# A change to a kernel

A Trainium2 kernel in Tile. Each change is traced through the code before it is run; then its result is given, and at the end why.

## The inputs

From the reference program:

~~~python
D_MODEL = 1024
BATCH = 1
SEQ = 512
DEPTH = 2
MEM_LEN = 256
BLOCK_Q = 128
H_A = 8
DH_A = 64
DC_A = 128
H_IDX = 8
DH_IDX = 64
TOPK_MAX = 256
H_SB = 8
DH_SB = 64
C_CONV = 512
CONV_W = 3
W_A = H_A * DH_A
W_SB = H_SB * DH_SB
W_BRANCH = 512
N_BRANCH = 3
H_X = 4
DH_X = 128
D_FF = 2816
N_BUCKETS = 32
MAX_DISTANCE = 128
DN_ALPHA = (2 * DEPTH) ** 0.25
DN_BETA = (8 * DEPTH) ** -0.25
LN_EPS = 1e-5
N_LN = 4
SPLITS = (W_A, DC_A, H_IDX * DH_IDX, DH_IDX, H_IDX, W_SB, W_SB, W_SB,
          C_CONV, C_CONV, C_CONV, D_MODEL, D_MODEL, D_MODEL)
P_TOTAL = sum(SPLITS)
kernel_name = "hybrid_dsa_stickbreak_shortconv_gated"
_drawn_inputs = setup_inputs
def setup_inputs(seed: int = 0) -> dict:
    key = jax.random.key(seed)
    ks = jax.random.split(key, 20)
    n = jax.random.normal
    f32 = jnp.float32
    return {
        "x": n(ks[0], (BATCH, SEQ, D_MODEL), f32),
        "mem": n(ks[1], (BATCH, MEM_LEN, D_MODEL), f32),
        "ln_g": 1.0 + 0.01 * n(ks[2], (DEPTH, N_LN, D_MODEL), f32),
        "ln_b": 0.01 * n(ks[3], (DEPTH, N_LN, D_MODEL), f32),
        "ffn_w_in": n(ks[4], (DEPTH, 2, D_MODEL, 2 * D_FF), f32) * D_MODEL ** -0.5,
        "ffn_w_out": n(ks[5], (DEPTH, 2, D_FF, D_MODEL), f32) * (D_FF ** -0.5 * DN_BETA),
        "w_mix_in": n(ks[6], (DEPTH, D_MODEL, P_TOTAL), f32) * D_MODEL ** -0.5,
        "b_gate": 0.01 * n(ks[7], (DEPTH, N_BRANCH, D_MODEL), f32),
        "kv_norm_g": 1.0 + 0.01 * n(ks[8], (DEPTH, DC_A), f32),
        "w_uk": n(ks[9], (DEPTH, H_A, DH_A, DC_A), f32) * DH_A ** -0.5,
        "w_uv": n(ks[10], (DEPTH, H_A, DC_A, DH_A), f32) * DC_A ** -0.5,
        "conv_w": n(ks[11], (DEPTH, CONV_W, C_CONV), f32) * CONV_W ** -0.5,
        "w_branch": n(ks[12], (DEPTH, N_BRANCH, W_BRANCH, D_MODEL), f32) * W_BRANCH ** -0.5,
        "w_mix_out": n(ks[13], (DEPTH, D_MODEL, D_MODEL), f32) * (D_MODEL ** -0.5 * DN_BETA),
        "xa_wq": n(ks[14], (DEPTH, D_MODEL, H_X * DH_X), f32) * D_MODEL ** -0.5,
        "xa_wkv": n(ks[15], (DEPTH, D_MODEL, 2 * H_X * DH_X), f32) * D_MODEL ** -0.5,
        "xa_wo": n(ks[16], (DEPTH, H_X * DH_X, D_MODEL), f32) * ((H_X * DH_X) ** -0.5 * DN_BETA),
        "rel_bias": 0.1 * n(ks[17], (N_BUCKETS, H_A), f32),
    }
def setup_inputs(seed=0):
    import zlib
    import numpy as np
    out = dict(_drawn_inputs(seed))
    spreads = {}
    factors = {'b_gate': 8.0, 'kv_norm_g': 8.0, 'rel_bias': 8.0}
    for name, (base, spread) in spreads.items():
        noise = np.random.default_rng([zlib.crc32(name.encode()), seed]).standard_normal(out[name].shape)
        drawn = base * np.exp(spread * noise) if base else spread * noise
        out[name] = __import__('jax').numpy.asarray(drawn.astype(out[name].dtype))
    for name, factor in factors.items():
        out[name] = (out[name] * factor).astype(out[name].dtype)
    return out
~~~

## The kernel

This version passes the check below.

~~~python
import math
from contextlib import ExitStack
import concourse.bass as bass
import concourse.tile as tile
from concourse import mybir
from concourse._compat import with_exitstack
F32 = mybir.dt.float32
F32R = mybir.dt.float32r
AF = mybir.ActivationFunctionType
OP = mybir.AluOpType
AX = mybir.AxisListType
DEPTH, S, D, M = 2, 512, 1024, 256
DFF = 2816
NJ = DFF // 128
NT = S // 128
KD = D // 128
H = 8
HX = 4
EPS = 1e-5
ALPHA = (2 * DEPTH) ** 0.25
IDX_SCALE = (8 ** -0.5) * (64 ** -0.5)
TOPK = 128
FAR = 1e30
LOW = 1e38
TAKEN = -3e38
CUT = -2e38
SKEW = 384
WARM = 16
@with_exitstack
def trunk_kernel(ctx: ExitStack, tc: tile.TileContext, x_in, xt_in, mem_in, ln_g, ln_b, ffn_in, ffn_out,
                 mix_in, b_gate, kv_g, w_u, conv_w, branch, mix_out, xa_q, xa_k, xa_v, xa_o,
                 rel_bias, onehot, out):
    nc = tc.nc
    V, A, G, PE = nc.vector, nc.scalar, nc.gpsimd, nc.tensor
    consts = ctx.enter_context(tc.tile_pool(name="consts", bufs=1))
    big = ctx.enter_context(tc.tile_pool(name="big", bufs=1))
    wp = ctx.enter_context(tc.tile_pool(name="wp", bufs=1))
    ar = ctx.enter_context(tc.tile_pool(name="ar", bufs=1))
    small = ctx.enter_context(tc.tile_pool(name="small", bufs=8))
    psum = ctx.enter_context(tc.tile_pool(name="psum", bufs=1, space=bass.MemoryType.PSUM))
    dram = ctx.enter_context(tc.tile_pool(name="dram", bufs=1, space=bass.MemoryType.DRAM))
    NBUF = {"A": 28, "B": 12, "C": 8, "D": 6, "T": 4, "G": 3}
    NBANK = {"Z": 2, "O": 2, "X": 2, "P": 2}
    def sb(tag, dt=F32, shape=(128, 512)):
        return ar.tile(list(shape), dt, name=f"a{tag}", tag=tag, bufs=NBUF[tag])
    def pair(tag, shape=(128, 512)):
        return sb(tag, F32R, shape), sb(tag, F32R, shape)
    def bank(tag, shape=(128, 512)):
        return psum.tile(list(shape), F32, name=f"p{tag}", tag=tag, bufs=NBANK[tag])
    def sm(n=1, tag="s1"):
        return small.tile([128, n], F32, name=tag, tag=tag, bufs=8 if tag in ("mx", "sums", "m8") else 4)
    def f(ap):
        return ap.bitcast(F32)
    def mm3(o, lhs, rhs, start, stop, late_rhs=False):
        lh, ll = lhs
        rh, rl = rhs
        PE.matmul(o, lh, rh, start=start, stop=False)
        if late_rhs:
            PE.matmul(o, ll, rh, start=False, stop=False)
            PE.matmul(o, lh, rl, start=False, stop=stop)
        else:
            PE.matmul(o, lh, rl, start=False, stop=False)
            PE.matmul(o, ll, rh, start=False, stop=stop)
    def split(dst, src):
        h, l = dst
        A.copy(h, src)
        V.tensor_sub(l, src, f(h))
    def cut(hl, *idx):
        return tuple(t[idx] for t in hl)
    def wst():
        return wp.tile([128, 1024], F32, name="wst", tag="wst", bufs=2)
    def score_tile():
        return big.tile([128, 1152], F32, name="scores", tag="scores")
    def load_unit(src, spare=False):
        st = score_tile()[:, :1024] if spare else wst()
        nc.sync.dma_start(st, src)
        return st
    def unit_pieces(src, n):
        st = wst()
        hl = [wp.tile([128, 1024], F32R, name=t, tag=t, bufs=4) for t in ("wh", "wl")]
        for i in range(n):
            c = (slice(None), slice(i * 1024 // n, (i + 1) * 1024 // n))
            nc.sync.dma_start(st[c], src[c])
            split(cut(hl, *c), st[c])
            yield hl
    def unit(src, ahead=3000):
        with tc.high_priority(offset=ahead):
            st = load_unit(src)
            h = wp.tile([128, 1024], F32R, name="wh", tag="wh", bufs=4)
            l = wp.tile([128, 1024], F32R, name="wl", tag="wl", bufs=4)
            A.copy(h, st)
            V.tensor_sub(l, st, f(h))
        return h, l
    ident = consts.tile([128, 128], F32, name="ident")
    G.memset(ident, 0.0)
    G.affine_select(out=ident, in_=ident, pattern=[[-1, 128]], compare_op=OP.not_equal, fill=1.0,
                    base=0, channel_multiplier=1)
    lowmask = consts.tile([128, 128], F32, name="lowmask")
    G.memset(lowmask, 0.0)
    G.affine_select(out=lowmask, in_=lowmask, pattern=[[-1, 128]], compare_op=OP.is_ge, fill=LOW,
                    base=0, channel_multiplier=1)
    neghalf = consts.tile([128, 4], F32, name="neghalf")
    G.memset(neghalf, -0.5)
    bg = consts.tile([128, DEPTH, 3, KD], F32, name="bg")
    cw = consts.tile([128, DEPTH, 3, 4], F32, name="cw")
    kvg = consts.tile([128, DEPTH, 128], F32, name="kvg")
    def load_tables():
        nc.gpsimd.dma_start(bg, b_gate)
        G.tensor_scalar(bg, bg, 0.5, None, op0=OP.mult)
        nc.gpsimd.dma_start(cw, conv_w)
        nc.gpsimd.dma_start(kvg, bass.AP(tensor=kv_g.tensor, offset=kv_g.offset,
                                         ap=[[0, 128], [128, DEPTH], [1, 128]]))
    X = {}
    def load_x():
        for tb in range(NT):
            for hf in range(2):
                X[tb, hf] = sb("A")
                nc.scalar.dma_start(X[tb, hf], x_in[tb * 128:(tb + 1) * 128, hf * 512:(hf + 1) * 512])
    xT = {}
    def new_xT():
        xT["h"] = big.tile([128, KD, S], F32R, name="xTh", tag="xTh")
        xT["l"] = big.tile([128, KD, S], F32R, name="xTl", tag="xTl")
    xr = {}
    def build_xT(tb, tag="X", raw=False):
        for c2 in range(2):
            p = bank(tag, (128, 4, 128))
            for i in range(4):
                PE.transpose(p[:, i, :], X[tb, c2][:, i * 128:(i + 1) * 128], ident)
            s = (slice(None), slice(4 * c2, 4 * c2 + 4), slice(tb * 128, (tb + 1) * 128))
            split((xT["h"][s], xT["l"][s]), p)
            for kp in (2 * c2, 2 * c2 + 1) if raw else ():
                if tb % 2 == 0:
                    xr[tb // 2, kp] = sb("A", shape=(128, 2, 256))
                A.copy(xr[tb // 2, kp][:, :, tb % 2 * 128:tb % 2 * 128 + 128], p[:, kp % 2 * 2:kp % 2 * 2 + 2, :])
    def proj(ps, w, t0=0, n=S):
        for k in range(KD):
            mm3(ps[:, t0:t0 + n], cut(w, slice(None), slice(k * 128, (k + 1) * 128)),
                (xT["h"][:, k, t0:t0 + n], xT["l"][:, k, t0:t0 + n]), k == 0, k == KD - 1)
    def proj_first(blocks):
        for t0 in (0, 256):
            for ps, w in blocks:
                proj(ps, w, t0, 256)
    vdr = dram.tile([H, 128, SKEW], F32, name="vdr")
    vrow = dram.tile([H, SKEW], F32, name="vrow")
    def bias_rows():
        oh = sb("T")[:32, :SKEW]
        nc.gpsimd.dma_start(oh, onehot)
        ohr = sb("T", F32R)[:32, :SKEW]
        V.tensor_copy(ohr, oh)
        rb = sb("T")[:32, :128]
        G.memset(rb, 0.0)
        nc.gpsimd.dma_start(rb[:, :H], rel_bias)
        rbs = cut(pair("G"), slice(0, 32), slice(0, 128))
        split(rbs, rb)
        p = bank("X")
        for i in range(2):
            PE.matmul(p[:, :SKEW], rbs[i], ohr, start=i == 0, stop=i == 1)
        t = sb("T")
        A.copy(t[:H, :SKEW], p[:H, :SKEW])
        far = sm(1, "far")
        V.tensor_copy(far[:H], t[:H, 0:1])
        V.tensor_scalar(t[:H, :SKEW], t[:H, :SKEW], far[:H], -1.0, op0=OP.subtract, op1=OP.mult)
        nc.gpsimd.dma_start(vrow, t[:H, :SKEW])
        nc.gpsimd.dma_start(vdr, vrow[:, None, :].to_broadcast([H, 128, SKEW]))
    def ln_load(l, i):
        gb = []
        for src in (ln_g, ln_b):
            for hf in range(2):
                t = sb("T")
                nc.scalar.dma_start(t, bass.AP(tensor=src.tensor, offset=src.offset + (l * 4 + i) * D + hf * 512,
                                               ap=[[0, 128], [1, 512]]))
                gb.append(t)
        return gb
    def resid(tb, hf, ps, coef, st):
        V.scalar_tensor_tensor(X[tb, hf], ps, coef, X[tb, hf], op0=OP.mult, op1=OP.add)
        V.bn_stats(st[:, hf, :], X[tb, hf])
    def layer_norm(tb, st, gb, final, tag="X", raw=False):
        mv = sm(2, "mv")
        V.bn_aggr(mv, st)
        rs = sm(1, "rs")
        V.tensor_scalar(rs, mv[:, 1:2], EPS / (ALPHA * ALPHA), None, op0=OP.add)
        G.tensor_tensor(rs, rs, neghalf[:, :1], op=OP.pow)
        for hf in range(2):
            c = slice(hf * 512, (hf + 1) * 512)
            V.scalar_tensor_tensor(X[tb, hf], X[tb, hf], mv[:, 0:1], gb[hf], op0=OP.subtract, op1=OP.mult)
            V.scalar_tensor_tensor(X[tb, hf], X[tb, hf], rs, gb[2 + hf], op0=OP.mult, op1=OP.add)
            if final:
                nc.scalar.dma_start(out[tb * 128:(tb + 1) * 128, c], X[tb, hf])
        if not final:
            build_xT(tb, tag, raw)
    def out_blocks(lhs, src, coef, l, i):
        nu = len(lhs) // 2
        gb = ln_load(l, i)
        new_xT()
        ws = [[unit(src(hf, u)) for u in range(nu)] for hf in range(2)]
        for tb in range(NT):
            st = small.tile([128, 2, 6], F32, name="st", tag="st", bufs=6)
            for hf in range(2):
                acc = bank("PZOX"[tb])
                for j in range(2 * nu):
                    mm3(acc, cut(lhs[j], slice(None), slice(tb * 128, (tb + 1) * 128)),
                        cut(ws[hf][j // 2], slice(None), slice(j % 2 * 512, (j % 2 + 1) * 512)),
                        j == 0, j == 2 * nu - 1)
                resid(tb, hf, acc, coef, st)
            layer_norm(tb, st, gb, False, "XPOX"[tb], True)
    def out_product(n, lhs_of, src, coef, l, i, hold, final=False, raw=False):
        lhs = []
        nu = n // 2
        sts = [small.tile([128, 2, 6], F32, name="st", tag="st", bufs=6) for _ in range(NT)]
        def step(acc, tb, u, w):
            for i2 in range(2):
                j = 2 * u + i2
                mm3(acc, cut(lhs[j], slice(None), slice(tb * 128, (tb + 1) * 128)),
                    cut(w, slice(None), slice(i2 * 512, (i2 + 1) * 512)), j == 0, j == n - 1)
        for hf in range(2):
            if hf == 1:
                gb = ln_load(l, i)
            accs = [bank("ZZOO"[tb]) for tb in range(NT)]
            held = []
            for u in range(nu):
                w = unit(src(hf, u))
                if hf == 0:
                    lhs += [lhs_of(2 * u), lhs_of(2 * u + 1)]
                if hf == 1 and u >= nu - hold:
                    held.append((u, w))
                    continue
                for tb in range(NT):
                    step(accs[tb], tb, u, w)
            if hf == 1 and not final:
                new_xT()
            for tb in range(NT):
                for u, w in held:
                    step(accs[tb], tb, u, w)
                resid(tb, hf, accs[tb], coef, sts[tb])
                if hf == 1:
                    layer_norm(tb, sts[tb], gb, final, "PXXX"[tb], raw)
    def token_sums():
        T = [[pair("B" if i < 3 else "CD"[kp], (128, 2, 256)) for kp in range(2)] for i in range(4)]
        t = [[sb("A", shape=(128, 2, 256)) for _ in range(2)] for _ in range(4)]
        for i in range(4):
            for kp in range(2):
                x11, x12, x21, x22 = xr[0, kp], xr[1, kp], xr[0, 2 + kp], xr[1, 2 + kp]
                if i == 0:
                    V.tensor_sub(t[0][kp], x11, x12)
                elif i == 1:
                    V.scalar_tensor_tensor(t[1][kp], t[0][kp], -1.0, x22, op0=OP.mult, op1=OP.subtract)
                elif i == 2:
                    V.tensor_sub(t[2][kp], x22, x12)
                else:
                    V.scalar_tensor_tensor(t[3][kp], t[1][kp], -1.0, x21, op0=OP.mult, op1=OP.subtract)
                split(T[i][kp], t[i][kp])
        xr.clear()
        return T
    def weight_sums(src_a, src_b, n):
        with tc.high_priority(offset=3000):
            lo, hi = (slice(None), slice(0, 512)), (slice(None), slice(512, 1024))
            a = load_unit(src_a, 2 * n % 3 == 2)
            b = load_unit(src_b, (2 * n + 1) % 3 == 2)
            b1 = b[hi]
            wa, s12, s34 = ([wp.tile([128, 1024], F32R, name=t, tag=t, bufs=4) for t in ("wh", "wl")]
                            for _ in range(3))
            split(wa, a)
            s1, s3 = sb("T"), sb("T")
            V.tensor_add(s1, b[lo], b[hi])
            V.tensor_add(s3, a[lo], b[lo])
            s2, s4 = sb("T"), sb("T")
            V.tensor_add(s2, s1, a[lo])
            split(cut(s12, *hi), s2)
            split(cut(s12, *lo), s1)
            split(cut(s34, *lo), s3)
            V.tensor_add(s4, a[hi], s2)
            split(cut(s34, *hi), s4)
            w22 = pair("D")
            split(w22, b1)
        return {"11": cut(wa, *lo), "12": cut(wa, *hi), "22": w22, "s1": cut(s12, *lo), "s2": cut(s12, *hi),
                "s3": cut(s34, *lo), "s4": cut(s34, *hi)}
    def glu(j, pa, pb, gT):
        t = sb("G")
        A.activation(t, pa, AF.Silu)
        gT.append(sb("A" if j < 20 else "C"))
        V.tensor_mul(gT[j], pb, t)
    def ffn(l, k, final=False, pre=None):
        gT = []
        first = []
        for j in range(2):
            for ab in range(2):
                first.append((bank("PZ"[j]), pre.pop(0) if pre else unit(ffn_in[l, k, j, ab])))
        T = token_sums()
        proj_first(first)
        for j in range(2):
            glu(j, first[2 * j][0], first[2 * j + 1][0], gT)
        def plain(j, tag):
            ps = []
            for ab in range(2):
                w = unit(ffn_in[l, k, j, ab])
                ps.append(bank(tag))
                proj(ps[-1], w)
            glu(j, ps[0], ps[1], gT)
        def product(o, w, rhs):
            for kb in range(4):
                mm3(o, cut(w, slice(None), slice(kb * 128, kb * 128 + 128)), rhs(kb),
                    kb == 0, kb == 3)
        def quadrant(kh, th):
            return lambda kb: tuple(xT[c][:, 4 * kh + kb, th * 256:th * 256 + 256] for c in "hl")
        def token_sum(i):
            return lambda kb: cut(T[i][kb // 2], slice(None), kb % 2, slice(None))
        plain(2, "P")
        for j in range(3, NJ - 1):
            w = weight_sums(ffn_in[l, k, j, 0], ffn_in[l, k, j, 1], j)
            p1, p26, p57, p34 = (bank(t, (128, 2, 256)) for t in "PXZO")
            s, t1, t2, t3 = (sb(t, shape=(128, 2, 256)) for t in "CGCG")
            product(p1[:, 0, :], w["11"], quadrant(0, 0))
            A.copy(s[:, 0, :], p1[:, 0, :])
            product(p26[:, 1, :], w["s2"], token_sum(1))
            product(p26[:, 0, :], w["12"], quadrant(1, 0))
            V.tensor_add(t1, p26, s[:, 0:1, :].to_broadcast([128, 2, 256]))
            A.activation(t1[:, 0, :], t1[:, 0, :], AF.Silu)
            product(p57[:, 0, :], w["s1"], token_sum(0))
            product(p57[:, 1, :], w["s3"], token_sum(2))
            V.tensor_add(t2, p57, t1[:, 1:2, :].to_broadcast([128, 2, 256]))
            V.tensor_add(s[:, 1, :], p57[:, 0, :], t2[:, 1, :])
            product(p34[:, 0, :], w["s4"], quadrant(1, 1))
            product(p34[:, 1, :], w["22"], token_sum(3))
            V.tensor_add(t3, p34, t2)
            A.activation(t3[:, 0, :], t3[:, 0, :], AF.Silu)
            gT.append(sb("A" if j < 20 else "C"))
            V.scalar_tensor_tensor(gT[j][:, :256], t3[:, 1, :], -1.0, t1[:, 0, :], op0=OP.mult, op1=OP.mult)
            V.scalar_tensor_tensor(gT[j][:, 256:], s[:, 1, :], -1.0, t3[:, 0, :], op0=OP.mult, op1=OP.mult)
            if l == 0 and k == 0 and j == 6:
                load_x()
        plain(NJ - 1, "X")
        if l == 0 and k == 0:
            with tc.issue_after(behind.ins):
                bias_rows()
        def parts(j):
            with tc.high_priority(offset=400):
                hl = pair("B" if j < 6 else "C" if j < 9 else "D" if j < 12 else "A")
                split(hl, gT[j])
            return hl
        out_product(NJ, parts, lambda hf, u: ffn_out[l, k, hf, u], 0.5 / ALPHA, l, 3 * k, 4, final,
                    k == 1 and not final)
    xsp = dram.tile([NT, 2, 128, 512], F32, name="xsp")
    def pack_q(tag, ps, t0=0, scale=None):
        out = []
        for hp in range(2):
            t = sb(tag, F32R)
            r, o = slice(hp * 64, hp * 64 + 64), slice(64 - hp * 64, 128 - hp * 64)
            if scale is None:
                A.copy(t[r, t0:], ps[r, t0:])
                V.tensor_sub(t[o, t0:], ps[r, t0:], f(t[r, t0:]))
            else:
                A.activation(t[r, t0:], ps[r, t0:], AF.Copy, scale=scale)
                V.scalar_tensor_tensor(t[o, t0:], ps[r, t0:], scale, f(t[r, t0:]), op0=OP.mult, op1=OP.subtract)
            out.append(t)
        return out
    def pack_k(pk):
        kd = [sb("B", F32R) for _ in range(2)]
        kl = []
        for hp in range(2):
            r = slice(hp * 64, hp * 64 + 64)
            for o in (hp, 1 - hp):
                A.copy(kd[hp][o * 64:o * 64 + 64, :], pk[r, :])
            kl.append(low_rows("B", pk, kd[hp], hp))
        return kd, kl
    def pack_v(pv):
        vr = sb("G")
        A.copy(vr, pv)
        pt = bank("X", (128, 4, 128))
        for b in range(4):
            PE.transpose(pt[:, b, :], vr[:, b * 128:(b + 1) * 128], ident)
        vt = []
        for hp in range(2):
            t = sb("B", F32R, (128, 4, 128))
            r, o = slice(hp * 64, hp * 64 + 64), slice(64 - hp * 64, 128 - hp * 64)
            A.copy(t[:, :, r], pt[:, :, r])
            V.tensor_sub(t[:, :, o], pt[:, :, r], f(t[:, :, r]))
            vt.append(t)
        return vt
    def head_values(vt, y, hp, pT, tag):
        r, o = slice(hp * 64, hp * 64 + 64), slice(64 - hp * 64, 128 - hp * 64)
        po = bank("O")
        for kb in range(4):
            for i in range(2):
                PE.matmul(po[:, kb * 128:], vt[hp][:, kb, :], pT[kb][i], start=kb == 0 and i == 0,
                          stop=kb == 3 and i == 1)
        t = sb(tag)
        A.copy(t[r, :], po[o, :])
        V.tensor_add(t[r, :], po[r, :], t[r, :])
        split(cut(y, r, slice(None)), t[r, :])
    def low_rows(tag, src, high, hp):
        t = sb(tag, F32R)
        r, o = slice(hp * 64, hp * 64 + 64), slice(64 - hp * 64, 128 - hp * 64)
        G.memset(f(t[o, :]), 0.0)
        V.tensor_sub(t[r, :], src[r, :], f(high[r, :]))
        return t
    def dot64(o, q, kd, kl, c0, W):
        PE.matmul(o, q[:, c0:c0 + 128], kd[:, :W], start=True, stop=False)
        PE.matmul(o, q[:, c0:c0 + 128], kl[:, :W], start=False, stop=True)
    def transposed(P):
        out = {}
        for group in ((0,), (1, 3), (2,)):
            pt = bank("X")
            n = 0
            for kb in group:
                out[kb] = slice(n, n + (4 - kb) * 128)
                for qb in range(kb, 4):
                    PE.transpose(pt[:, n:n + 128], P[qb][:, kb * 128:(kb + 1) * 128], ident)
                    n += 128
            pT = pair("D")
            split(cut(pT, slice(None), slice(0, n)), pt[:, :n])
            for kb in group:
                out[kb] = cut(pT, slice(None), out[kb])
        return out
    def mixer(l):
        for tb in range(NT):
            for hf in range(2):
                nc.scalar.dma_start(xsp[tb, hf], X[tb, hf])
                del X[tb, hf]
        def block(i, t0=0):
            w = unit(mix_in[l, i])
            ps = bank("P")
            proj(ps, w, t0, S - t0)
            return ps
        first = [(bank(t), unit(mix_in[l, i])) for t, i in (("P", 0), ("P", 1), ("Z", 6), ("Z", 7))]
        proj_first(first)
        yc, ya, yb, acc = [], [], [], {}
        def conv_in(pcc, pch):
            c = sb("G")
            A.copy(c, pcc)
            z = small.tile([128, S + 4], F32, name="zc", tag="zc", bufs=1)
            G.memset(z[:, :2], 0.0)
            V.tensor_mul(z[:, 2:S + 2], pch, c)
            return z
        def conv(j):
            z = z0 if j == 0 else conv_in(block(6 + 3 * j), block(7 + 3 * j))
            y = sb("G")
            A.activation(y, z[:, 2:S + 2], AF.Copy, scale=cw[:, l, 2, j:j + 1])
            V.scalar_tensor_tensor(y, z[:, 1:S + 1], cw[:, l, 1, j:j + 1], y, op0=OP.mult, op1=OP.add)
            V.scalar_tensor_tensor(y, z[:, 0:S], cw[:, l, 0, j:j + 1], y, op0=OP.mult, op1=OP.add)
            pcb = block(8 + 3 * j)
            V.tensor_mul(y, pcb, y)
            yc.append(pair("A"))
            split(yc[j], y)
        z0 = conv_in(first[2][0], first[3][0])
        raw = sb("T")
        A.copy(raw, first[0][0])
        pt = bank("X", (128, 4, 128))
        for b in range(4):
            PE.transpose(pt[:, b, :], raw[:, b * 128:(b + 1) * 128], ident)
        cn = sb("T", shape=(128, 4, 128))
        ss = sm(4, "ss")
        for b in range(4):
            A.activation(cn[:, b, :], pt[:, b, :], AF.Square, accum_out=ss[:, b:b + 1])
        rk = sm(4, "rk")
        G.tensor_scalar(rk, ss, 1.0 / 128, EPS, op0=OP.mult, op1=OP.add)
        G.tensor_tensor(rk, rk, neghalf, op=OP.pow)
        for b in range(4):
            V.scalar_tensor_tensor(cn[:, b, :], pt[:, b, :], rk[:, b:b + 1], kvg[:, l, :], op0=OP.mult,
                                   op1=OP.mult)
        pt = bank("X")
        for b in range(4):
            PE.transpose(pt[:, b * 128:(b + 1) * 128], cn[:, b, :], ident)
        ckT = pair("A")
        split(ckT, pt)
        pik = first[1][0]
        raw = sb("T")
        A.copy(raw, pik)
        ikd, ikl = pair("D")
        for o in (0, 64):
            s = (slice(o, o + 64), slice(None))
            A.copy(ikd[s], pik[0:64, :])
            V.tensor_sub(ikl[s], pik[0:64, :], f(ikd[s]))
        pt = bank("X", (128, 4, 128))
        for b in range(4):
            PE.transpose(pt[:, b, :], raw[:, b * 128:(b + 1) * 128], ident)
        iw = small.tile([128, 4, 8], F32, name="iw", tag="iw", bufs=2)
        A.activation(iw, pt[:, :, 64:72], AF.Copy, scale=IDX_SCALE)
        scores = score_tile()
        sc = {1: scores[:, 0:256], 2: scores[:, 256:640], 3: scores[:, 640:1152]}
        for p in range(4):
            iq = pack_q("B", block(2 + p, 128), 128)
            for hp in range(2):
                h = 2 * p + hp
                for qb in (1, 2, 3):
                    W = (qb + 1) * 128
                    z = bank("Z")
                    dot64(z[:, :W], iq[hp], ikd, ikl, qb * 128, W)
                    r = sb("T")
                    A.activation(r[:, :W], z[:, :W], AF.Relu)
                    wcol = iw[:, qb, h:h + 1]
                    if h == 0:
                        V.tensor_scalar(sc[qb][:, :W], r[:, :W], wcol, None, op0=OP.mult)
                    else:
                        V.scalar_tensor_tensor(sc[qb][:, :W], r[:, :W], wcol, sc[qb][:, :W],
                                               op0=OP.mult, op1=OP.add)
        for qb in (1, 2, 3):
            d = slice(qb * 128, (qb + 1) * 128)
            V.tensor_sub(sc[qb][:, d], sc[qb][:, d], lowmask)
        def topk_rounds(r0, r1):
            for r in range(r0, r1):
                for qb in (1, 2, 3):
                    W = (qb + 1) * 128
                    m8 = sm(8, "m8")
                    V.max(m8, sc[qb][:, :W])
                    V.match_replace(out=sc[qb][:, :W], in_to_replace=m8, in_values=sc[qb][:, :W],
                                    imm_value=TAKEN)
                    if r == TOPK // 8 - 1:
                        V.tensor_scalar(sc[qb][:, :W], sc[qb][:, :W], CUT, FAR, op0=OP.is_gt, op1=OP.mult)
        def sb_proj(p):
            q = pack_q("B", block(18 + 3 * p))
            kd, kl = pack_k(block(19 + 3 * p))
            vt = pack_v(block(20 + 3 * p))
            yb.append(pair("A"))
            return q, kd, kl, vt
        def sb_weights(pr, hp):
            q, kd, kl, vt = pr
            P = []
            for qb in range(4):
                W = (qb + 1) * 128
                d = slice(qb * 128, W)
                z = bank("Z")
                dot64(z[:, :W], q[hp], kd[hp], kl[hp], qb * 128, W)
                m = sb("T")
                A.activation(m[:, :W], z[:, :W], AF.Sigmoid, scale=-0.125)
                s = sb("C")
                A.activation(s[:, :W], z[:, :W], AF.Sigmoid, scale=0.125)
                for t, fill in ((m, 1.0), (s, 0.0)):
                    G.affine_select(out=t[:, d], in_=t[:, d], pattern=[[-1, 128]], compare_op=OP.is_gt,
                                    fill=fill, base=0, channel_multiplier=1)
                mr = m[:, :W][:, ::-1]
                ins = V.tensor_tensor_scan(mr, mr, mr, 1.0, op0=OP.mult, op1=OP.bypass)
                G.tensor_mul(s[:, :W - 1], s[:, :W - 1], m[:, 1:W])
                P.append(s)
            return P, ins
        def open_gate(b, j, tag="G"):
            pg = block(34 + 8 * b + j)
            g = sb(tag)
            A.activation(g, pg, AF.Tanh, scale=0.5, bias=bg[:, l, b, j:j + 1])
            return g
        def gate(b, j, ys, w, i, g=None):
            g = g or open_gate(b, j)
            pb = bank("P")
            for k in range(4):
                mm3(pb, cut(w, slice(None), slice(i * 512 + k * 128, i * 512 + (k + 1) * 128)), ys[k],
                    k == 0, k == 3)
            if j in acc:
                V.scalar_tensor_tensor(g, g, 1.0, pb, op0=OP.add, op1=OP.mult)
                V.tensor_add(acc[j], acc[j], g)
            else:
                acc[j] = sb("A")
                V.scalar_tensor_tensor(acc[j], g, 1.0, pb, op0=OP.add, op1=OP.mult)
        def gates(b, jp, ys, early={}):
            w = unit(branch[l, jp, b])
            for i in range(2):
                gate(b, 2 * jp + i, ys, w, i, early.get(2 * jp + i))
        pend = None
        for st in range(8):
            p, hp = divmod(st, 2)
            if hp == 0:
                pr = sb_proj(p)
            P, ins = sb_weights(pr, hp)
            pT = transposed(pend[3]) if pend else None
            if st < 4:
                conv(st)
            else:
                gates(2, st - 4, yc)
            if pend:
                head_values(*pend[:3], pT, pend[4])
            pend = (pr[3], yb[p], hp, P, "T")
            with tc.issue_after(ins.ins):
                topk_rounds(*((st, st + 1) if st < 4 else (3 * st - 8, 3 * st - 5)))
        w_st = load_unit(w_u[l])
        pt = bank("X")
        for p in range(4):
            PE.transpose(pt[:, p * 128:(p + 1) * 128], w_st[:, p * 128:(p + 1) * 128], ident)
        wuk, wuv = pair("B"), pair("A")
        split(wuk, pt)
        split(wuv, w_st[:, 512:])
        def expand(w, p):
            ps = bank("Z")
            mm3(ps, cut(w, slice(None), slice(p * 128, (p + 1) * 128)), ckT, True, True)
            return ps
        def dsa_proj(p):
            q = pack_q("B", block(30 + p), 0, -0.125)
            kd, kl = pack_k(expand(wuk, p))
            return q, kd, kl, pack_v(expand(wuv, p))
        def dsa_weights(pr, p, hp):
            h = 2 * p + hp
            q, kd, kl, vt = pr
            toep = small.tile([128, 256], F32, name="toep", tag="toep", bufs=2)
            nc.scalar.dma_start(toep, bass.AP(tensor=vdr.tensor, offset=vdr.offset + h * 128 * SKEW + 128,
                                              ap=[[SKEW - 1, 128], [1, 256]]))
            P = []
            for qb in range(4):
                W = (qb + 1) * 128
                z = bank("Z")
                dot64(z[:, :W], q[hp], kd[hp], kl[hp], qb * 128, W)
                n0 = max(W - 256, 0)
                V.tensor_add(z[:, n0:W], z[:, n0:W], toep[:, 256 - (W - n0):])
                e = sb("C")
                mx = sm(1, "mx")
                V.tensor_tensor_reduce(out=e[:, :W], in0=z[:, :W], in1=sc[qb][:, :W] if qb else lowmask,
                                       scale=1.0, scalar=3e38, op0=OP.add, op1=OP.min, accum_out=mx)
                sums = sm(1, "sums")
                A.activation(e[:, :W], e[:, :W], AF.Exp, scale=-1.0, bias=mx, accum_out=sums)
                V.reciprocal(sums, sums)
                V.tensor_scalar(e[:, :W], e[:, :W], sums, None, op0=OP.mult)
                P.append(e)
            return P
        for st in range(8):
            p, hp = divmod(st, 2)
            if st == 0:
                pT = transposed(pend[3])
            if hp == 0:
                pr = dsa_proj(p)
                ya.append(pair("A"))
            if st == 0:
                head_values(*pend[:3], pT, pend[4])
            P = dsa_weights(pr, p, hp)
            pT = transposed(pend[3]) if st else None
            if hp == 0:
                gw = unit(branch[l, p, 1])
            gate(1, st, yb, gw, hp)
            if st:
                head_values(*pend[:3], pT, pend[4])
            pend = (pr[3], ya[p], hp, P, "G")
        pT = transposed(pend[3])
        early = {j: open_gate(0, j, "T") for j in range(4)}
        mT = memory_load()
        head_values(*pend[:3], pT, pend[4])
        kT = memory_keys(l, mT)
        mg = []
        for jp in range(4):
            gates(0, jp, ya, early)
            for j in (2 * jp, 2 * jp + 1):
                mg.append(pair("B" if j < 6 else "C"))
                split(mg[j], acc[j])
        for tb in range(NT):
            for hf in range(2):
                X[tb, hf] = sb("A")
                nc.scalar.dma_start(X[tb, hf], xsp[tb, hf])
        out_product(len(mg), mg.__getitem__, lambda hf, u: mix_out[l, hf, u], 0.5 / ALPHA, l, 1, 4)
        return kT, mT
    def memory_load():
        mT = [pair("A", (128, 2, M)) for _ in range(4)]
        for i in range(4):
            t = sb("C", shape=(128, 2, M))
            nc.scalar.dma_start(t, mem_in[i])
            split(mT[i], t)
        return mT
    def memory_keys(l, mT):
        kT = [pair("A", (128, 2, M)) for _ in range(2)]
        for h in range(HX):
            w = unit(xa_k[l, h])
            ps = bank("Z")
            for k in range(KD):
                mm3(ps[:, :M], cut(w, slice(None), slice(k * 128, (k + 1) * 128)),
                    cut(mT[k // 2], slice(None), k % 2, slice(None)), k == 0, k == KD - 1)
            split(cut(kT[h // 2], slice(None), h % 2, slice(None)), ps[:, :M])
        return kT
    def memory_values(l, mT, between):
        vs = [pair("A") for _ in range(2)]
        ps = [bank("P") for _ in range(2)]
        ws = [unit(xa_v[l, u]) for u in range(4)]
        for mb in range(2):
            for k in range(KD):
                mm3(ps[mb], cut(mT[k // 2], slice(None), k % 2, slice(mb * 128, (mb + 1) * 128)),
                    cut(ws[k // 2], slice(None), slice(k % 2 * 512, (k % 2 + 1) * 512)), k == 0, k == KD - 1)
            split(vs[mb], ps[mb])
            between(mb)
        return vs
    def cross(l, kT, mT):
        scale = 128 ** -0.5
        first = [(bank("P" if h < 2 else "Z"), unit(xa_q[l, h])) for h in range(HX)]
        q = [pair("B") for _ in range(HX)]
        oT = []
        def queries(t):
            c = (slice(None), slice(t * 256, t * 256 + 256))
            for h in range(HX):
                proj(*first[h], t * 256, 256)
            for h in range(HX):
                split(cut(q[h], *c), first[h][0][c])
        def weights(t, h):
            e = sb("C", shape=(128, 2, M))
            z = bank("O", (128, 2, M))
            for i in range(2):
                qb = 2 * t + i
                mm3(z[:, i, :], cut(q[h], slice(None), slice(qb * 128, (qb + 1) * 128)),
                    cut(kT[h // 2], slice(None), h % 2, slice(None)), True, True)
            mx = sm(2, "mx")
            V.tensor_reduce(mx, z, axis=AX.X, op=OP.max)
            V.tensor_scalar(mx, mx, -scale, None, op0=OP.mult)
            sums = sm(2, "sums")
            for i in range(2):
                A.activation(e[:, i, :], z[:, i, :], AF.Exp, scale=scale, bias=mx[:, i:i + 1],
                             accum_out=sums[:, i:i + 1])
            V.reciprocal(sums, sums)
            for i in range(2):
                V.tensor_scalar(e[:, i, :], e[:, i, :], sums[:, i:i + 1], None, op0=OP.mult)
            return e
        def turned(e):
            pt = bank("X", (128, 2, 256))
            for mb in range(2):
                for i in range(2):
                    PE.transpose(pt[:, mb, i * 128:(i + 1) * 128], e[:, i, mb * 128:(mb + 1) * 128], ident)
            pT = pair("D", (128, 2, 256))
            split(pT, pt)
            return pT
        def values(t, h, pT):
            o = bank("O")
            for mb in range(2):
                mm3(o[:, :256], cut(vs[mb], slice(None), slice(h * 128, (h + 1) * 128)),
                    cut(pT, slice(None), mb, slice(None)), mb == 0, mb == 1, True)
            split(cut(oT[h], slice(None), slice(t * 256, t * 256 + 256)), o[:, :256])
        queries(0)
        e = {(0, h): weights(0, h) for h in range(HX)}
        queries(1)
        e.update({(1, h): weights(1, h) for h in range(HX)})
        order = [(t, h) for t in range(2) for h in range(HX)]
        pT = {}
        def turn(n):
            if n < len(order):
                pT[n] = turned(e[order[n]])
        vs = memory_values(l, mT, lambda mb: turn(mb))
        oT += [pair("A") for _ in range(HX)]
        for n, (t, h) in enumerate(order):
            values(t, h, pT[n])
            turn(n + 2)
        out_blocks(oT, lambda hf, u: xa_o[l, hf, u], 1.0 / ALPHA, l, 2)
    new_xT()
    with tc.high_priority(offset=9000):
        warm = bank("O")
        for n in range(WARM):
            PE.transpose(warm[:, n % 4 * 128:n % 4 * 128 + 128], ident, ident)
    with tc.high_priority(offset=8000):
        w = [unit_pieces(ffn_in[0, 0, 0, i], 2) for i in range(2)]
        for n in range(8):
            if n in (0, 2):
                w0 = next(w[0])
            t = xr[n // 4, n % 4] = sb("A", shape=(128, 2, 256))
            nc.sync.dma_start(t, xt_in[n // 4, n % 4])
            s = (slice(None), slice(2 * (n % 4), 2 * (n % 4) + 2), slice(n // 4 * 256, n // 4 * 256 + 256))
            split((xT["h"][s], xT["l"][s]), t)
            if n == 3:
                next(w[1])
                w1 = next(w[1])
                w2 = unit(ffn_in[0, 0, 1, 0], 0)
                w3 = unit(ffn_in[0, 0, 1, 1], 0)
    mark = sm(1, "far")
    behind = G.tensor_copy(mark, f(xT["h"][:, 7, 255:256]))
    with tc.issue_after(behind.ins):
        load_tables()
    pre = [w0, w1, w2, w3]
    for l in range(DEPTH):
        ffn(l, 0, pre=pre)
        cross(l, *mixer(l))
        ffn(l, 1, final=l == DEPTH - 1)
def _layout(inp):
    import numpy as np
    a = {k: np.asarray(v) for k, v in inp.items()}
    L = DEPTH
    c = np.ascontiguousarray
    def cols(w):
        n = w.shape[-1] // 128
        return w.reshape(L, KD, 128, n, 128).transpose(0, 3, 2, 1, 4).reshape(L, n, 128, 1024)
    def rows(w):
        n = w.shape[1] // 256
        return w.reshape(L, n, 2, 128, 2, 512).transpose(0, 4, 1, 3, 2, 5).reshape(L, 2, n, 128, 1024)
    w = a["ffn_w_in"].reshape(L, 2, KD, 128, 2, NJ, 128)
    ffn_in = w.transpose(0, 1, 5, 4, 3, 2, 6).reshape(L, 2, NJ, 2, 128, 1024)
    ffn_out = a["ffn_w_out"].reshape(L, 2, NJ // 2, 2, 128, 2, 512).transpose(0, 1, 5, 2, 4, 3, 6)
    ffn_out = ffn_out.reshape(L, 2, 2, NJ // 2, 128, 1024)
    o = np.cumsum([0, 512, 128, 512, 64, 8, 512, 512, 512, 512, 512, 512, 1024, 1024, 1024])
    qa, ckv, iq, ik, iw, qs, ks, vs, cb, cc, ch, ga, gb, gc = [
        a["w_mix_in"][:, :, o[i]:o[i + 1]] for i in range(14)]
    def b(t, j):
        return t[:, :, j * 128:(j + 1) * 128]
    pad = np.zeros((L, D, 56), np.float32)
    parts = [ckv, ik, iw, pad, iq]
    parts += [b(t, j) for j in range(4) for t in (cc, ch, cb)]
    parts += [b(t, j) for j in range(4) for t in (qs, ks, vs)]
    parts += [qa, ga, gb, gc]
    mix_in = cols(np.concatenate(parts, axis=-1))
    br = a["w_branch"].reshape(L, 3, 4, 128, 4, 2, 128).transpose(0, 4, 1, 3, 5, 2, 6)
    br = br.reshape(L, 4, 3, 128, 1024)
    wuk = a["w_uk"].reshape(L, 4, 128, 128).transpose(0, 2, 1, 3).reshape(L, 128, 512)
    wuv = a["w_uv"].transpose(0, 2, 1, 3).reshape(L, 128, 512)
    xk, xv = a["xa_wkv"][:, :, :512], a["xa_wkv"][:, :, 512:]
    xv = xv.reshape(L, 4, 2, 128, 512).transpose(0, 1, 3, 2, 4).reshape(L, 4, 128, 1024)
    idx = 256 - np.arange(SKEW)
    n = np.maximum(idx, 0)
    nf = np.maximum(n, 1).astype(np.float32)
    large = 16 + (np.log(nf / np.float32(16)) / np.float32(math.log(8.0)) * np.float32(16)).astype(np.int32)
    bucket = np.where(n < 16, n, np.minimum(large, 31))
    onehot = ((np.arange(32)[:, None] == bucket[None, :]) & (idx >= 0)[None, :]).astype(np.float32)
    return {k: c(v) for k, v in {
        "x": a["x"].reshape(S, D), "xt": a["x"].reshape(2, 256, 4, 2, 128).transpose(0, 2, 4, 3, 1),
        "mem": a["mem"].reshape(M, 4, 2, 128).transpose(1, 3, 2, 0), "ln_g": a["ln_g"], "ln_b": a["ln_b"],
        "ffn_in": ffn_in, "ffn_out": ffn_out, "mix_in": mix_in,
        "b_gate": a["b_gate"].reshape(L, 3, KD, 128).transpose(3, 0, 1, 2),
        "kv_g": a["kv_norm_g"], "w_u": np.concatenate([wuk, wuv], axis=-1),
        "conv_w": a["conv_w"].reshape(L, 3, 4, 128).transpose(3, 0, 1, 2),
        "branch": br, "mix_out": rows(a["w_mix_out"]), "xa_q": cols(a["xa_wq"]), "xa_k": cols(xk),
        "xa_v": xv, "xa_o": rows(a["xa_wo"]), "rel_bias": a["rel_bias"], "onehot": onehot}.items()}
def kernel(**inputs):
    import concourse.bacc as _bacc
    import concourse.tile as _tile
    from concourse import mybir as _mybir
    from concourse.bass_utils import run_bass_kernel_spmd as _run
    nc = _bacc.Bacc("TRN2", target_bir_lowering=False, num_devices=1)
    arrays, args = {}, []
    for name, v in _layout(inputs).items():
        arrays[f"in_{name}"] = v
        args.append(nc.dram_tensor(f"in_{name}", v.shape, _mybir.dt.from_np(v.dtype), kind="ExternalInput").ap())
    args.append(nc.dram_tensor("out_x", (S, D), F32, kind="ExternalOutput").ap())
    with _tile.TileContext(nc, schedule_with_timeline_sim=True) as tc:
        trunk_kernel(tc, *args)
    r = _run(nc, [arrays], core_ids=[0])
    return r.results[0]["out_x"].reshape(1, S, D)
~~~

## The check

Each version is built for the chip and then run in the instruction-level simulator with its race detector on. The run must end, and the outputs must be finite and agree with the reference within bounds. A version can fail by a data race, a semaphore race, a deadlock, NaN or inf, wrong values, a read of memory that it has not written, or a refusal by the build. The simulator fills memory that was never written with NaN and refuses most reads of bytes that still belong to an earlier tile. Tile gives a tile its slot at its first write; tiles of one tag take their slots in the order in which the code first writes them, while other ready work may be reordered; a deadlock over slots is found when the kernel is built.

## Change 1, to the kernel above

~~~diff
--- before.py
+++ after.py
@@ -181,11 +181,15 @@
         V.tensor_scalar(rs, mv[:, 1:2], EPS / (ALPHA * ALPHA), None, op0=OP.add)
         G.tensor_tensor(rs, rs, neghalf[:, :1], op=OP.pow)
         for hf in range(2):
-            c = slice(hf * 512, (hf + 1) * 512)
             V.scalar_tensor_tensor(X[tb, hf], X[tb, hf], mv[:, 0:1], gb[hf], op0=OP.subtract, op1=OP.mult)
-            V.scalar_tensor_tensor(X[tb, hf], X[tb, hf], rs, gb[2 + hf], op0=OP.mult, op1=OP.add)
-            if final:
-                nc.scalar.dma_start(out[tb * 128:(tb + 1) * 128, c], X[tb, hf])
+            n = 2 if final and tb == NT - 1 else 1
+            for q in range(n):
+                d = slice(q * 512 // n, (q + 1) * 512 // n)
+                V.scalar_tensor_tensor(X[tb, hf][:, d], X[tb, hf][:, d], rs, gb[2 + hf][:, d], op0=OP.mult,
+                                       op1=OP.add)
+                if final:
+                    (nc.sync if q else nc.scalar).dma_start(
+                        out[tb * 128:(tb + 1) * 128, hf * 512 + d.start:hf * 512 + d.stop], X[tb, hf][:, d])
         if not final:
             build_xT(tb, tag, raw)
     def out_blocks(lhs, src, coef, l, i):
@@ -206,12 +210,12 @@
     def out_product(n, lhs_of, src, coef, l, i, hold, final=False, raw=False):
         lhs = []
         nu = n // 2
-        sts = [small.tile([128, 2, 6], F32, name="st", tag="st", bufs=6) for _ in range(NT)]
-        def step(acc, tb, u, w):
+        sts = [small.tile([128, 3, 6], F32, name="st", tag="st", bufs=6) for _ in range(NT)]
+        def step(acc, tb, u, w, c0=0, c1=512):
             for i2 in range(2):
                 j = 2 * u + i2
-                mm3(acc, cut(lhs[j], slice(None), slice(tb * 128, (tb + 1) * 128)),
-                    cut(w, slice(None), slice(i2 * 512, (i2 + 1) * 512)), j == 0, j == n - 1)
+                mm3(acc[:, c0:c1], cut(lhs[j], slice(None), slice(tb * 128, (tb + 1) * 128)),
+                    cut(w, slice(None), slice(i2 * 512 + c0, i2 * 512 + c1)), j == 0, j == n - 1)
         for hf in range(2):
             if hf == 1:
                 gb = ln_load(l, i)
@@ -229,9 +233,16 @@
             if hf == 1 and not final:
                 new_xT()
             for tb in range(NT):
-                for u, w in held:
-                    step(accs[tb], tb, u, w)
-                resid(tb, hf, accs[tb], coef, sts[tb])
+                if final and hf == 1 and tb == NT - 1:
+                    parts = [(0, 256), (256, 512)]
+                else:
+                    parts = [(0, 512)]
+                for c0, c1 in parts:
+                    for u, w in held:
+                        step(accs[tb], tb, u, w, c0, c1)
+                    x = X[tb, hf][:, c0:c1]
+                    V.scalar_tensor_tensor(x, accs[tb][:, c0:c1], coef, x, op0=OP.mult, op1=OP.add)
+                    V.bn_stats(sts[tb][:, hf + c0 // 256, :], x)
                 if hf == 1:
                     layer_norm(tb, sts[tb], gb, final, "PXXX"[tb], raw)
     def token_sums():
~~~

### Trace

1. The diff, hunk by hunk.
 - Hunk 1 (`layer_norm`): the scale-and-shift and the output DMA run in `n` column pieces. `n` is 2 for `final and tb == NT - 1` and 1 otherwise. It touches `X[tb, hf]`, `gb[2 + hf]`, `out`, and the queues of `nc.scalar` and `nc.sync`.
 - Hunk 2 (`out_product` head): the `st` tiles grow from `[128, 2, 6]` to `[128, 3, 6]`, tag `st`, `bufs=6`. `step` gains a column range `c0:c1` on `acc` and on `w`.
 - Hunk 3 (`out_product` tail): `resid` is inlined over `parts`, either `[(0, 512)]` or two 256-column halves. Statistics go to entry `hf + c0 // 256` of `sts[tb]`.

2. Hunk 1, ranges. With `n = 1`, `q = 0` gives `d = slice(0, 512)`, the whole tile, as before. With `n = 2`, `q = 0` gives `0:256` and `q = 1` gives `256:512`. For `hf = 1` the output columns are `512:768` and `768:1024`. Every column is written once, from the matching columns of `X`, and `gb[2 + hf][:, d]` takes the same columns. The removed `c` has no remaining user in `layer_norm`, since the DMA now builds its own column range.

3. Hunk 1, order. Could the store of columns 0:256 race with the second multiply on 256:512? The two touch disjoint columns, and each store follows its own write through Tile's dependency tracking. Moving one store to `nc.sync` changes only the issuing queue. The destinations in `out` do not overlap, so no order between the two stores is needed.

4. Hunk 2, `step`. With the defaults, `acc[:, 0:512]` and `w` columns `i2*512 : i2*512+512` are the old slices. With `c0 = 256`, `c1 = 512`, the weight columns are `256:512` for `i2 = 0` and `768:1024` for `i2 = 1`, which match output columns 256:512 of this half. The shapes agree: stationary 128 by 128, moving 128 by 256, output 128 by 256.

5. Hunk 3, accumulation in the last block. The split happens only when `final`, so in `ffn(1, 1)`, where `n = 22`, `nu = 11` and `hold = 4`. At `hf = 1`, units 0 to 6 run at full width over `accs[3]`, with `start` on `j == 0`. Units 7 to 10 are held, and then run first for columns 0:256 and then for 256:512. Does any held step set `start` again and clear written bits over the bank? Its `j` runs from 14 to 21, so `j == 0` is never true. On hardware, both halves therefore add onto bits that the full-width matmuls set. `stop` is set at `j == 21` in each half; the Trainium skill's PSUM page says the last-matmul flag has no observable effect on hardware.

6. Hunk 3, bank sharing. VectorE reads `accs[3][:, 0:256]` while TensorE still has matmuls for columns 256:512 of the same bank. The PSUM page makes overlapping accesses by two engines to one bank and quadrant an error, even at disjoint columns. Under Tile, same-bank accesses by two engines within one tensor are serialized, so the second half waits for the read. That costs overlap and produces no collision.

7. Hunk 3, the name `parts`. Inside `out_product` it is a new local list. The function `parts` in `ffn` arrives as the argument `lhs_of` and is called through that name, so nothing is shadowed.

8. Statistics entries, written side. The line is `V.bn_stats(sts[tb][:, hf + c0 // 256, :], x)`. On an ordinary block `parts = [(0, 512)]`, so `c0 = 0`: `hf = 0` writes entry 0 and `hf = 1` writes entry 1. Entry 2 is not written. In the final call at `tb = 3`: `hf = 0` writes entry 0, and `hf = 1` writes entry 1 for `c0 = 0` and entry 2 for `c0 = 256`. Entry 2 is written in that single case.

9. Statistics entries, read side. Which entries does the aggregation read? `layer_norm` begins with `V.bn_aggr(mv, st)`, which lies above hunk 1 and is unchanged. The caller passes `sts[tb]` whole: `layer_norm(tb, sts[tb], gb, final, "PXXX"[tb], raw)`. The operand is therefore all of `[128, 3, 6]`, 18 floats per partition, of which an ordinary block has written 12.

10. First trip. `ffn(0, 0)` calls `out_product` with `final=False`. Four `st` tiles are taken, and `hf = 0` and `hf = 1` write entries 0 and 1 of each. At `hf = 1`, `tb = 0`, `bn_aggr` reads bytes 0 to 71 of `sts[0]`, while bytes 48 to 71 have no writer. Could some earlier line fill them? No memset of `st` is printed, and `mm3`, `ln_load` and `resid` do not touch entry 2. These four tiles are the first users of tag `st` with six slots, so no earlier tile of the tag has left data there either. The bytes hold the simulator's NaN fill.

11. Later trips. The call from `mixer` (`n = 8`, not final) repeats it for all four blocks, as do `ffn(0, 1)` and `ffn(1, 0)`. In the final call, blocks 0 to 2 repeat it and only block 3 is complete. Slots reused by then may hold bytes of an earlier `st` tile only in entries 0 and 1, which the new tile overwrites; entry 2 still has no writer. `out_blocks` allocates its own `[128, 2, 6]` tile and fills both entries, so it stays sound while sharing the tag.

12. Consequence if the read were only data. The NaN in entry 2 would enter the mean and variance in `mv`, then `rs`, every column of `X[0, 0]`, and `build_xT`. NaN is thus the symptom of the same unwritten read, one instruction later.

13. Space. The `st` slot grows by 24 bytes of payload in each of six slots; that growth is small.

14. Weighing. The column ranges and the extra DMA queue hold up. The new third statistics entry does not: it exists in every tile `out_product` takes, is written in one block out of all of them, and `V.bn_aggr(mv, st)` reads it every time. The fault is certain on every schedule and is met at the first layer norm of the kernel. The forecast is failure by a read of never-written memory, with NaN as the alternative way it could be reported.

Verdict before the run: it reads memory that it has not written, or goes out of bounds (chance of passing: 3 in 100).

### Result

The version read memory that it had not written, or went out of bounds.

~~~text
RuntimeError: Attempt to read data for sbuf tensor st_3013 (id: 436) accessed memory that's partially uninitialized
~~~

## Why change 1 failed

Another version passed the same check. Against the failing version (the hunks that bear on the fault; 2 others are left out):

~~~diff
--- before.py
+++ after.py
@@ -210,12 +206,12 @@
     def out_product(n, lhs_of, src, coef, l, i, hold, final=False, raw=False):
         lhs = []
         nu = n // 2
-        sts = [small.tile([128, 3, 6], F32, name="st", tag="st", bufs=6) for _ in range(NT)]
-        def step(acc, tb, u, w, c0=0, c1=512):
+        sts = [small.tile([128, 2, 6], F32, name="st", tag="st", bufs=6) for _ in range(NT)]
+        def step(acc, tb, u, w):
             for i2 in range(2):
                 j = 2 * u + i2
-                mm3(acc[:, c0:c1], cut(lhs[j], slice(None), slice(tb * 128, (tb + 1) * 128)),
-                    cut(w, slice(None), slice(i2 * 512 + c0, i2 * 512 + c1)), j == 0, j == n - 1)
+                mm3(acc, cut(lhs[j], slice(None), slice(tb * 128, (tb + 1) * 128)),
+                    cut(w, slice(None), slice(i2 * 512, (i2 + 1) * 512)), j == 0, j == n - 1)
         for hf in range(2):
             if hf == 1:
                 gb = ln_load(l, i)
@@ -233,16 +229,9 @@
             if hf == 1 and not final:
                 new_xT()
             for tb in range(NT):
-                if final and hf == 1 and tb == NT - 1:
-                    parts = [(0, 256), (256, 512)]
-                else:
-                    parts = [(0, 512)]
-                for c0, c1 in parts:
-                    for u, w in held:
-                        step(accs[tb], tb, u, w, c0, c1)
-                    x = X[tb, hf][:, c0:c1]
-                    V.scalar_tensor_tensor(x, accs[tb][:, c0:c1], coef, x, op0=OP.mult, op1=OP.add)
-                    V.bn_stats(sts[tb][:, hf + c0 // 256, :], x)
+                for u, w in held:
+                    step(accs[tb], tb, u, w)
+                resid(tb, hf, accs[tb], coef, sts[tb])
                 if hf == 1:
                     layer_norm(tb, sts[tb], gb, final, "PXXX"[tb], raw)
     def token_sums():
~~~

The cause is the statistics tile that `out_product` takes: `sts = [small.tile([128, 3, 6], F32, ...) for _ in range(NT)]`. The only writer is `V.bn_stats(sts[tb][:, hf + c0 // 256, :], x)`. With `parts = [(0, 512)]` it writes entry 0 at `hf = 0` and entry 1 at `hf = 1`. Entry 2 is written only for `final and hf == 1 and tb == NT - 1`, at `c0 = 256`.

`layer_norm(tb, sts[tb], ...)` passes the whole tile, and `V.bn_aggr(mv, st)` reads 18 floats per partition where 12 were written. Bytes 48 to 71 have no writer. The message says "partially uninitialized" of `st_3013`, which fits. It does not name the block; the first is likely `tb = 0` of `ffn(0, 0)`.

The same `bn_aggr` line stands in the passing kernel, protected by the `[128, 2, 6]` shape, whose two entries `resid` fills. The repair restores that shape, and `resid` in place of the split loop, so no index 2 remains. This cures the fault rather than silencing it.

The deciding rule is the checker's stated refusal to read unwritten memory; the shape mismatch is in the code. A chip could be harmed too: by the code, leftover bytes would enter the mean and variance. The damage on a chip was not run.

The trace in hindsight. The forecast was right, and by the true cause. Steps 8 to 10 decided it: entry 2 unwritten, `bn_aggr` reading the whole tile, and the first trip through `ffn(0, 0)`.

Recounted: 3 × 6 × 4 = 72 bytes, with entry 2 at bytes 48 to 71. For step 5, `n = 22` gives `nu = 11`, held units 7 to 10, and `j` from 14 to 21. For step 4, `i2 = 1` with `c0 = 256` gives weight columns 768 to 1024. For step 13, each `st` slot grows by 24 bytes of payload.



The result settles the doubt between steps 10 and 12: the read itself is refused before any NaN is reported. It does not settle the split accumulation, the bank sharing or the second DMA queue of steps 3, 5 and 6. The printed hunks of the passing version drop the first two; its output stores are not printed.

To carry over. When a change enlarges a statistics tile for one special block, list for every ordinary block which entries are written, and compare that with what the aggregating instruction reads when it is handed the whole tile.
